# A change to a kernel

A Trainium2 kernel in raw Bass. Each change is traced through the code before it is run; then its result is given, and at the end why.

## The inputs

From the reference program:

~~~python
D_MODEL = 1024
BATCH = 1
SEQ = 256
DEPTH = 2
DEC_BATCH = 8
DEC_SEQ = 1
PAST_LEN = 2048
PAGE_SIZE = 128
N_EVEN = (DEPTH + 1) // 2
N_ODD = DEPTH // 2
ALPHA = (2 * DEPTH) ** 0.25
BETA = (8 * DEPTH) ** -0.25
LN_EPS = 1e-5
MIX_WIDTH = D_MODEL
A_HEADS = 4
A_DK = 128
A_DV = 128
A_WIDTH = A_HEADS * A_DV
A_CHUNK = 64
B_WIDTH = MIX_WIDTH - A_WIDTH
POOL_SIZES = (2, 4, 8, 16)
B_GROUPS = len(POOL_SIZES)
B_GW = B_WIDTH // B_GROUPS
POOL_CTX = max(POOL_SIZES) - 1
IN_A_WIDTH = 2 * A_HEADS * A_DK + 2 * A_WIDTH + B_WIDTH
C_HEADS = 16
C_KV_HEADS = 2
C_GROUP = C_HEADS // C_KV_HEADS
C_HD = 64
WINDOW = 128
C_SCALE = C_HD ** -0.5
IN_C_WIDTH = (C_HEADS + 2 * C_KV_HEADS) * C_HD
N_MEM = 256
M_HEADS = 4
M_HD = D_MODEL // M_HEADS
M_SCALE = M_HD ** -0.5
PEER_HEADS = 8
N_KEYS = 128
N_EXPERTS = N_KEYS * N_KEYS
PEER_DQ = 256
PEER_TOPK = 16
PEER_BLOCK = 128
kernel_name = 'hybrid_hgrn2_pool_swa_peer_step'
F32 = jnp.float32
~~~

The reference program's inputs, by name, type and shape:

~~~text
x_prompt: float32 [1, 256, 1024]
x_sample: float32 [8, 1, 1024]
mem_prompt: float32 [1, 256, 1024]
state_hgrn: float32 [1, 8, 4, 128, 128]
state_pool: float32 [1, 8, 15, 512]
cache_swa_k: float32 [1, 8, 128, 2, 64]
cache_swa_v: float32 [1, 8, 128, 2, 64]
cache_mem_k: float32 [2, 8, 256, 4, 256]
cache_mem_v: float32 [2, 8, 256, 4, 256]
w_in_a: float32 [1, 1024, 2560]
hgrn_gamma: float32 [2, 512]
hgrn_norm_g: float32 [1, 512]
pool_w: float32 [1, 4, 128, 128]
pool_scale: float32 [1, 512]
w_out_a: float32 [1, 1024, 1024]
w_in_c: float32 [1, 1024, 1280]
attn_sinks: float32 [1, 16]
w_out_c: float32 [1, 1024, 1024]
mem_wq: float32 [2, 1024, 1024]
mem_wkv: float32 [2, 1024, 2048]
mem_wo: float32 [2, 1024, 1024]
peer_wq: float32 [2, 1024, 2048]
peer_subkeys: float32 [2, 8, 2, 128, 128]
peer_u: float32 [2, 16384, 1024]
peer_v: float32 [2, 16384, 1024]
ln_g: float32 [2, 3, 1024]
ln_b: float32 [2, 3, 1024]
~~~

## The kernel

This version passes the check below. Parts that the changes do not touch are left out, as marked.

~~~python
from contextlib import ExitStack
import concourse.bass as bass
from concourse import mybir
F32 = mybir.dt.float32
F32R = mybir.dt.float32r
U32 = mybir.dt.uint32
ALU = mybir.AluOpType
ACT = mybir.ActivationFunctionType
AX = mybir.AxisListType.X
P = 128
D = 1024
DC = D // P
TP = 256
# ... lines 14 to 20 left out
BLK = 16
# ... lines 22 to 32 left out
NKEYS = 128
LOWEST = -3.0e38
SLOTS = 4
HC = DC // 2
KEYS_LATER = 3
C_ID, C_ONE, C_MEAN, C_HEAD, C_IOTA = (n * P for n in range(5))
# ... lines 39 to 44 left out
        step = Step(nc, io, top)
# ... lines 46 to 60 left out
class Step:
    def __init__(self, nc, io, top):
        self.nc, self.io = nc, io
        self.sb = lambda name, shape, dt=F32, ctx=top: ctx.enter_context(nc.sbuf_tensor(name, shape, dt))
        self.ring, self.ring_lo = self.pair("slab_ring", [P, SLOTS, D], "slab_ring_lo", [P, SLOTS, DC, P])
# ... lines 66 to 80 left out
        self.u_split = nc.alloc_semaphore("u_half_slab_split")
# ... lines 82 to 104 left out
    def pair(self, name, shape, name_r, shape_r, ctx=None):
# ... lines 106 to 113 left out
    ones = property(lambda s: s.const[:, C_ONE:C_ONE + P])
# ... lines 115 to 153 left out
    def slab(self, n):
        return self.ring[:, n % SLOTS, :].rearrange("p (c m) -> p c m", c=DC)
# ... lines 156 to 171 left out
    def load_constants(self):
        nc, io = self.nc, self.io
        x_ready = [self.sem(f"x_half_loaded{g}") for g in range(2)]
        with nc.Block("constants", no_gpsimd_drain=True) as block:
# ... lines 176 to 190 left out
            def _(act):
                for g, cs in enumerate(halves):
                    act.wait_ge(x_ready[g], 16)
                    nc.scalar.activation(xh[:, cs], self.x[:, cs], ACT.Copy).then_inc(x_split, 1)
# ... lines 195 to 213 left out
def split_high(step, act, n):
    nc, k = step.nc, step.split_number[n]
    step.wait_slab(act, n)
    for g in range(2):
# ... lines 218 to 223 left out
        nc.scalar.activation(step.slab_hi[:, (k + 1) % 2, cs], step.slab(n)[:, cs], ACT.Copy).then_inc(step.slab_hi_ready, 1)
def split_low(step, engine, n, halves):
    nc, k = step.nc, step.split_number[n]
    for g in halves:
        cs = slice(g * HC, (g + 1) * HC)
        engine.wait_ge(step.slab_hi_ready, 2 * k + g + 1)
        (nc.gpsimd if engine is nc.gpsimd else nc.vector).tensor_tensor(
            step.ring_lo[:, n % SLOTS, cs], step.slab(n)[:, cs], step.slab_hi[:, (k + 1) % 2, cs].bitcast(F32),
            ALU.subtract).then_inc(step.slab_lo_ready[g], 1)
def slabs_split(step, pool, n, halves=(0,)):
    for g in halves:
        pool.wait_ge(step.slab_lo_ready[g], step.split_number[n] + 1)
def product(step, pe, n, bank, s_part=None, operand=None, width=T, between=None):
# ... lines 237 to 240 left out
    for c in range(DC):
        if c % HC == 0:
            pe.wait_ge(step.slab_lo_ready[c // HC], k + 1)
# ... lines 244 to 247 left out
        last = nc.tensor.matmul(out, wl[:, c, :], xh[:, c, :], start=False, stop=(c == DC - 1))
# ... lines 249 to 255 left out
class Fold:
    def __init__(self, step, layer, which, count, room):
        self.step, self.layer, self.which, self.count = step, layer, which, count
# ... lines 259 to 282 left out
        self.read = step.sem(f"query_chunk_read_{tag}")
        self.corrected = step.sem(f"query_chunk_corrected_{tag}")
    bank = staticmethod(lambda k: (k + 3) % QUERY_BANKS)
# ... lines 286 to 290 left out
        step, nc = self.step, self.step.nc
# ... lines 292 to 313 left out
    def scalar(self, act, result, scale, after):
        step, nc = self.step, self.step.nc
        hi = step.operand[0]
        split_high(step, act, self.base)
        for c in range(DC):
            nc.scalar.activation(hi[:, c, :], step.mixed[:, c, :], ACT.Copy).then_inc(self.mixed_hi, 1)
        nc.scalar.activation(step.later[:, 0, :, T:TX], step.ln[:, self.sub].rearrange("p w c -> p c w"),
                             ACT.Copy).then_inc(self.mixed_hi, 1)
# ... lines 322 to 330 left out
        def columns(k):
            act.wait_ge(step.product_done, step.product_count(self.query + k))
            nc.scalar.activation(self.columns[:, k, :], step.ps[:, self.bank(k), T:TX], ACT.Copy,
# ... lines 334 to 364 left out
    def vector(self, dve, result, scale, after):
        step, nc = self.step, self.step.nc
        hi, lo = step.operand
        for c in range(DC):
            dve.wait_ge(self.mixed_hi, c + 1)
            nc.vector.tensor_tensor(lo[:, c, :], step.mixed[:, c, :], hi[:, c, :].bitcast(F32),
                                    ALU.subtract).then_inc(self.mixed_lo, 1)
            if c == HC - 1:
                split_low(step, dve, self.base, (1,))
        dve.wait_ge(self.mixed_hi, DC + 1)
        nc.vector.tensor_tensor(step.later[:, 1, :, T:TX], step.ln[:, self.sub].rearrange("p w c -> p c w"),
                                step.later[:, 0, :, T:TX].bitcast(F32), ALU.subtract)
        split_low(step, dve, self.base + 1, (1,))
        scaled = lambda j: (dve.wait_ge(self.scaled_hi, j + 1),
                            nc.vector.scalar_tensor_tensor(out=step.later[:, 1, j, 0:T], in0=step.x[:, j, :], scalar=self.g(j),
                                                           in1=step.later[:, 0, j, 0:T].bitcast(F32), op0=ALU.mult,
                                                           op1=ALU.subtract).then_inc(self.scaled_lo, 1))
# ... lines 382 to 393 left out
        for j in range(DC):
            nc.vector.tensor_tensor(step.x[:, j, :], step.x[:, j, :], mean, ALU.subtract).then_inc(self.centred, 1)
# ... lines 396 to 425 left out
        step, nc = self.step, self.step.nc
# ... lines 427 to 465 left out
def out_and_peer_query(step, layer, big, qT, keys, keys_ready):
    nc, io = step.nc, step.io
    NQ = 2 * PH
    L = f"_{layer}"
    flat = big[:].rearrange("p n t -> p (n t)")
    fold = Fold(step, layer, 1, NQ, flat)
    step.rstd = flat[:, 16 * T:17 * T]
    xh, xl = step.operand
    result = lambda k: qT[:, k, :]
    with nc.Block(f"out_cross_{layer}", no_gpsimd_drain=True) as block:
# ... lines 476 to 488 left out
        def _(act):
            def normed(n):
                j = n - 1
                if 0 <= j < DC:
# ... lines 493 to 496 left out
                    nc.scalar.activation(xh[:, j, :], step.x[:, j, :], ACT.Copy).then_inc(s_xh, 1)
            fold.scalar(act, result, 1.0, normed)
        @block.vector
        def _(dve):
            def scaled_and_low(n):
# ... lines 502 to 504 left out
                if 0 <= j < DC:
                    dve.wait_ge(s_xh, j + 1)
                    nc.vector.tensor_tensor(xl[:, j, :], step.x[:, j, :], xh[:, j, :].bitcast(F32), ALU.subtract)
# ... lines 508 to 512 left out
def memory_product(step, pe, n, k, mem, bank, s_read, early=2):
# ... lines 514 to 517 left out
    w = step.slab(n)
# ... lines 519 to 528 left out
def memory_copy(step, act, n, k, bank, s_read):
    nc = step.nc
    act.wait_ge(step.product_done, step.product_count(n))
    if k < DC:
        nc.scalar.activation(step.mem_k[:, k, :], step.ps[:, bank, 0:NMEM], ACT.Copy).then_inc(s_read, 1)
    else:
        out = step.mem_v[:, :, (k - DC) * P:(k - DC + 1) * P]
        nc.scalar.activation(out, step.ps[:, bank, 0:NMEM].rearrange("p (m f) -> p m f", m=NMEM // P),
                             ACT.Copy).then_inc(s_read, 1)
class MemoryProducts:
    def __init__(self, step, layer, base, mem, bank):
        self.step, self.base, self.mem, self.bank_of = step, base, mem, bank
        self.values_T = None
        self.read = step.sem(f"memory_chunk_copied{layer}")
# ... lines 543 to 559 left out
    def copy(self, act, k):
        step, nc = self.step, self.step.nc
        act.wait_ge(step.product_done, step.product_count(self.base + k))
        if k < DC:
            nc.scalar.activation(step.mem_k[:, k, :], self.bank(k)[:, 0:NMEM], ACT.Copy).then_inc(self.read, 1)
        else:
            nc.scalar.activation(self.values_T[:, k % 2, :], self.bank(k)[:, 0:NMEM], ACT.Copy).then_inc(self.copied, 1)
    def copy_transposed(self, act, k):
        if k < DC:
            return
        step, nc = self.step, self.step.nc
        act.wait_ge(self.turned, k - DC + 1)
        out = step.mem_v[:, :, (k - DC) * P:(k - DC + 1) * P]
        nc.scalar.activation(out, self.bank(k)[:, NMEM:2 * NMEM].rearrange("p (m f) -> p m f", m=NMEM // P),
                             ACT.Copy).then_inc(self.read, 1)
def hgrn_pool_mixer(step, layer):
# ... lines 576 to 579 left out
    with ExitStack() as ctx:
        def sb(name, shape, c=ctx, dt=F32):
            return step.sb(name, shape, dt, ctx=c)
# ... lines 583 to 604 left out
        with ExitStack() as c1, nc.Block("mixer_in", no_gpsimd_drain=True) as block:
# ... lines 606 to 637 left out
            def _(act):
# ... lines 639 to 642 left out
                for j, what in enumerate(order):
# ... lines 644 to 651 left out
                    elif what == "i":
                        nc.scalar.activation(vi[:, h * TP:(h + 1) * TP], bank[:, 0:TP], ACT.Copy)
                        nc.scalar.activation(vi[:, NP + h * TS:NP + (h + 1) * TS], bank[:, TP:T],
                                             ACT.Copy).then_inc(s_cp, 1)
                    else:
                        nc.scalar.activation(u_ext[:, h, CTX:CTX + TP], bank[:, 0:TP], ACT.Copy)
                        nc.scalar.activation(s_ext[:, h, :, CTX], bank[:, TP:T], ACT.Copy).then_inc(s_cp, 1)
            @block.vector
            def _(dve):
# ... lines 661 to 663 left out
                link(nc.vector.tensor_tensor(lbt[:, 1:3, :], gam[:], lbt[:, 0:1, :].to_broadcast([P, 2, H4]),
                                             ALU.subtract))
# ... lines 666 to 671 left out
                for j, what in enumerate(order):
                    if j + 2 < 20:
                        split_low(step, dve, base + j + 2, (1,))
                    if j >= N_SIG:
                        continue
                    dve.wait_ge(s_sig, j + 2)
                    h, sj = j % 4, sig[:, j % 2, :]
                    for lo, hi, a, b in ((0, TP, h * TP, (h + 1) * TP), (TP, T, NP + h * TS, NP + (h + 1) * TS)):
                        if what == "f":
                            last = nc.vector.tensor_scalar(fg[:, a:b], sj[:, lo:hi], oml[:, h:h + 1], lb[:, h:h + 1],
                                                           ALU.mult, ALU.add)
                        else:
                            dst = qs if what == "q" else sg
                            last = nc.vector.tensor_tensor(dst[:, a:b], sj[:, lo:hi], ps[:, j % 4, lo:hi], ALU.mult)
# ... lines 686 to 688 left out
        with ExitStack() as ctx2:
# ... lines 690 to 706 left out
            with ExitStack() as c1, nc.Block("mixer_lags", no_gpsimd_drain=True) as block:
# ... lines 708 to 727 left out
                HALF = NP // BLK // 2
# ... lines 729 to 733 left out
                def _(pe):
                    def spread(k):
# ... lines 736 to 740 left out
                        nc.tensor.matmul(ps[:, 6, :], step.ones,
# ... lines 742 to 755 left out
                    for j in range(BLK):
# ... lines 757 to 759 left out
                        for half in range(2):
                            w = HALF * LAG[j]
                            last = nc.tensor.matmul(ps[:, 2 * (j % 2) + half, 0:w], step.ones,
# ... lines 763 to 784 left out
                def _(pool):
# ... lines 786 to 790 left out
                    def decay_state(quarter):
                        cs = slice(quarter * NS // 4, (quarter + 1) * NS // 4)
# ... lines 793 to 797 left out
                    for part in range(2):
                        cs = slice(part * NS // 2, (part + 1) * NS // 2)
# ... lines 800 to 822 left out
                def _(dve):
# ... lines 824 to 827 left out
                    for h in range(H4):
                        cols = slice(h * TP, (h + 1) * TP)
# ... lines 830 to 835 left out
                    nc.vector.tensor_tensor(blocks(kd[:]), ends, cb, ALU.subtract).then_inc(s_kd, 1)
# ... lines 837 to 841 left out
                    def difference(j):
                        if j >= 3:
                            dve.wait_ge(s_pr, j - 1)
                        nc.vector.tensor_tensor(packed(dif, j), cb[:, :, j:], cb[:, :, :LAG[j]],
                                                ALU.subtract).then_inc(s_dif, 1)
# ... lines 847 to 891 left out
            with ExitStack() as c1, nc.Block("mixer_chain", no_gpsimd_drain=True) as block:
# ... lines 893 to 920 left out
                def _(pe):
                    def transposes(tile):
# ... lines 923 to 925 left out
                        for which, src in enumerate((kd, vi)):
                            for h in range(H4):
                                cols = slice(h * TP + tile * P, h * TP + (tile + 1) * P)
# ... lines 929 to 969 left out
                def _(act):
                    def evict(g):
                        first = P if g == 0 else 0
# ... lines 973 to 975 left out
                        nc.scalar.activation(inter[:, g % 2, first:], ps[:, 2 + g % 2, first:], ACT.Copy).then_inc(s_ev, 1)
                    for n in range(NBLK):
# ... lines 978 to 980 left out
                        nc.scalar.activation(tok_k[:, n % 2, :], ps[:, 5, :], ACT.Copy,
# ... lines 982 to 985 left out
                    nc.scalar.activation(rows_s[:], ps[:, 7, 0:P], ACT.Copy).then_inc(s_sr, 1)
                    evict(QUADS - 1)
                @block.vector
                def _(dve):
                    def add_inter(g):
                        first = 1 if g == 0 else 0
                        dve.wait_ge(s_iT, g + 1)
                        y = ps[:, 2 + g % 2, :].rearrange("p (n h t) -> p h n t", n=4, h=H4)[:, :, first:, 0:BLK]
                        o = out_h[:, 0:NP].rearrange("p (h n t) -> p h n t", h=H4, t=BLK)[:, :, 4 * g + first:4 * g + 4, :]
                        nc.vector.tensor_tensor(o, o, y, ALU.add).then_inc(s_ia, 1)
                    for n in range(NBLK):
# ... lines 997 to 999 left out
                        for h in range(H4):
# ... lines 1001 to 1003 left out
                            else:
# ... lines 1005 to 1007 left out
                                end = h * TP + (n + 1) * BLK - 1
                                ins = nc.vector.scalar_tensor_tensor(
                                    out=state[:, (n + 1) % 3, h, :], in0=state[:, n % 3, h, :],
                                    scalar=ecum[:, end:end + 1], in1=ps[:, n % 2, h * P:(h + 1) * P],
# ... lines 1012 to 1020 left out
        with ExitStack() as c1, nc.Block("mixer_gate", no_gpsimd_drain=True) as block:
# ... lines 1022 to 1037 left out
            def _(pool):
                src, first = u_ext, 0
                for lev in range(H4):
                    shift = 1 << lev
                    first += shift
# ... lines 1043 to 1045 left out
                    nc.gpsimd.tensor_tensor(dst[:, lev:, first:], src[:, lev:, first:],
                                            src[:, lev:, first - shift:CTX + TP - shift], ALU.add).then_inc(s_win, 1)
# ... lines 1048 to 1051 left out
                nc.gpsimd.tensor_tensor(pooled[:, :, 0:TP], pooled[:, :, 0:TP], u_ext[:, :, CTX:],
                                        ALU.subtract).then_inc(s_pool, 1)
# ... lines 1054 to 1065 left out
            def _(act):
# ... lines 1067 to 1071 left out
                for g in range(H4):
                    act.wait_ge(s_py, g + 1)
                    nc.scalar.activation(step.mixed[:, H4 + g, :], ps[:, 4 + g, 0:T], ACT.Copy, scale=psc[:, g:g + 1])
            @block.vector
            def _(dve):
# ... lines 1077 to 1081 left out
                nc.vector.tensor_tensor(pooled[:, :, TP:T], sums[:], s_ext[:, :, :, CTX],
                                        ALU.subtract).then_inc(s_pool, 1)
# ... lines 1084 to 1086 left out
                for h in range(H4):
                    for lo, hi, a, b in ((0, TP, h * TP, (h + 1) * TP), (TP, T, NP + h * TS, NP + (h + 1) * TS)):
                        nc.vector.scalar_tensor_tensor(out=step.mixed[:, h, lo:hi], in0=out_h[:, a:b],
                                                       scalar=ng[:, h:h + 1], in1=sg[:, a:b],
                                                       op0=ALU.mult, op1=ALU.mult)
def window_mixer(step, layer):
    nc, io, ps = step.nc, step.io, step.ps
    base = step.used
    with ExitStack() as ctx:
        def sb(name, shape, c=ctx, dt=F32):
            return step.sb(name, shape, dt, ctx=c)
# ... lines 1098 to 1104 left out
        mem, mem_lo = step.pair("memory_T1", [P, DC, NMEM], "memory_lo1", [P, DC, NMEM], ctx)
        mem_hi = sb("memory_hi1", [P, DC, NMEM], ctx, F32R)
# ... lines 1107 to 1115 left out
        with nc.Block("window_in", no_gpsimd_drain=True) as block:
# ... lines 1117 to 1130 left out
            def _(dve):
                for j in range(1, 14):
                    split_low(step, dve, base + j, (1,))
                    if j >= 10:
                        cs = slice(2 * (j - 10), 2 * (j - 9))
                        dve.wait_ge(s_mh, j - 9)
                        nc.vector.tensor_tensor(mem_lo[:, cs], mem[:, cs], mem_hi[:, cs].bitcast(F32), ALU.subtract)
# ... lines 1138 to 1144 left out
            def _(act):
                split_high(step, act, base + 1)
                for j in range(12):
                    split_high(step, act, base + j + 2)
                    if j >= 8:
                        cs = slice(2 * (j - 8), 2 * (j - 7))
                        act.wait_ge(late, 32)
                        nc.scalar.activation(mem_hi[:, cs], mem[:, cs], ACT.Copy).then_inc(s_mh, 1)
                    act.wait_ge(step.product_done, step.product_count(base + j))
                    if j < 8:
                        ins = nc.scalar.activation(step.q[:, j, :], ps[:, j % 4, 0:T], ACT.Copy, scale=HD ** -0.5)
                    elif j < 10:
                        ins = nc.scalar.activation(kT[:, j - 8, :], ps[:, j % 4, 0:T], ACT.Copy)
                    else:
                        ins = nc.scalar.activation(v_T[:, j - 10, :], ps[:, j % 4, 0:T], ACT.Copy)
# ... lines 1160 to 1162 left out
        with ExitStack() as c1, nc.Block("window_prompt", no_gpsimd_drain=True) as block:
# ... lines 1164 to 1184 left out
            def _(pool):
# ... lines 1186 to 1190 left out
                for e in range(2):
                    rows = slice(e * HD, (e + 1) * HD)
# ... lines 1193 to 1210 left out
            def _(pe):
                def scores(h):
                    e, j, kv = h % 2, h // 2, h // (HEADS_C // KV)
                    rows = slice(e * HD, (e + 1) * HD)
# ... lines 1215 to 1257 left out
            def _(dve):
# ... lines 1259 to 1261 left out
                def head_scores(h):
# ... lines 1263 to 1268 left out
                    for t, (lo, hi) in enumerate(QK):
                        last = nc.vector.tensor_reduce(neg[:, b, t:t + 1], sc[:, b, lo:hi], AX, ALU.max, negate=True)
                    link(last)
                    nc.vector.tensor_scalar(neg[:, b, :], neg[:, b, :], nsnk[:, h:h + 1], None, ALU.min).then_inc(s_m, 1)
                def head_rest(h):
# ... lines 1274 to 1277 left out
                    for t, (lo, hi) in enumerate(QK):
                        last = nc.vector.tensor_scalar(sc[:, b, lo:hi], sc[:, b, lo:hi], den[:, b, t:t + 1], None, ALU.mult)
                    last.then_inc(s_p, 1)
                def head_out(h):
                    e = h % 2
                    rows = slice(e * HD, (e + 1) * HD)
# ... lines 1284 to 1297 left out
            def _(act):
                def head_exp(h):
# ... lines 1300 to 1303 left out
                    for t, (lo, hi) in enumerate(QK):
                        nc.scalar.activation(sc[:, b, lo:hi], sc[:, b, lo:hi], ACT.Exp, bias=neg[:, b, t:t + 1],
                                             accum_out=den[:, b, t:t + 1])
                    nc.scalar.activation(esk[:, b, :], neg[:, b, :], ACT.Exp, bias=snk[:, h:h + 1]).then_inc(s_e, 1)
                def head_copy(h):
# ... lines 1309 to 1311 left out
                    nc.scalar.activation(pt[:, h % 2, :], ps[:, 2 + h % 2, 0:3 * P], ACT.Copy).then_inc(s_pt, 1)
                for h in range(HEADS_C):
                    head_exp(h)
                    if h == 0:
                        for kv in range(KV):
                            act.wait_ge(s_vT, kv + 1)
                            nc.scalar.activation(vt[:, :, kv, :], ps[:, 4 + kv, 0:TP].rearrange("p (a b) -> p a b", a=2),
                                                 ACT.Copy).then_inc(s_vc, 1)
                            nc.scalar.activation(vs[:, kv, :], ps[0:TS, 4 + kv, TP:TP + P], ACT.Copy).then_inc(s_vc, 1)
# ... lines 1321 to 1330 left out
        with ExitStack() as c1, nc.Block("window_sample", no_gpsimd_drain=True) as block:
# ... lines 1332 to 1374 left out
            def _(act):
# ... lines 1376 to 1381 left out
                nc.scalar.activation(own, ps[:, 2, 0:P].rearrange("p (a w r) -> p a w r", w=4, r=8), ACT.Copy).then_inc(s_pc, 1)
                act.wait_ge(s_o, 1)
                nc.scalar.activation(rows_o[:], ps[:, 3, 0:P], ACT.Copy).then_inc(s_or, 1)
            @block.vector
            def _(dve):
# ... lines 1387 to 1397 left out
                for e in range(2):
                    rows = slice(e * HD, (e + 1) * HD)
                    nc.vector.tensor_copy(dst[rows, :, :, TP:T], o[rows, :, e])
def cross_attention(step, layer):
    nc, io, ps = step.nc, step.io, step.ps
    base = step.used
    L = f"_{layer}"
    ck, cv = step.cache
    NR = P // MH
    with ExitStack() as ctx:
        own = step.own[:, 0:TS * MH * 2 * NR]
        own_row = bass.AP(step.own, 0, [step.own[:].ap[0], [MH * 2 * NR + 1, TS], [2 * NR, MH], [NR, 2]])
        with ExitStack() as c1, nc.Block("cross_attention" + L, no_gpsimd_drain=True) as block:
# ... lines 1411 to 1413 left out
            sm = step.sb("cross_small" + L, [P, 2, 2, 2], ctx=c1)
            ss = step.sb("cross_sample_p" + L, [P, NMEM], ctx=c1)
            ssm = step.sb("cross_sample_small" + L, [P, 2], ctx=c1)
# ... lines 1417 to 1534 left out
            def _(act):
# ... lines 1536 to 1543 left out
                def head_copy(h):
# ... lines 1545 to 1547 left out
                    nc.scalar.activation(pt[:, h % 2].rearrange("p a b -> p (a b)"), ps[:, 2 + h % 2, :],
                                         ACT.Copy).then_inc(s_pt, 1)
                act.wait_ge(s_zero, 1)
                nc.scalar.activation(own_row, step.q[:, :, TP:T].rearrange("p (h c) b -> p b h c", h=MH),
                                     ACT.Copy).then_inc(s_sq, 1)
# ... lines 1553 to 1563 left out
                nc.scalar.activation(own_row, ps[:, 7, 256:512].rearrange("p (c h r) -> p r h c", c=2, h=MH)[:, 0:TS],
                                     ACT.Copy).then_inc(s_sy, 1)
                head_copy(3)
                act.wait_ge(s_vs, 1)
                nc.scalar.activation(ss[:], ps[:, 6, 0:MHD], ACT.Copy).then_inc(s_so, 1)
# ... lines 1569 to 1609 left out
def peer(step, layer):
    nc, io, ps = step.nc, step.io, step.ps
    L = f"_{layer}"
    with ExitStack() as ctx:
        big = step.sb("expert_activations" + L, [P, NKEYS, T], ctx=ctx)
        rows = step.sb("decoded_expert_rows" + L, [P, 2, TOPK // 2], U32, ctx=ctx)
        gates = step.sb("decoded_gates" + L, [P, TOPK // 2], ctx=ctx)
        flat = big[:].rearrange("p n t -> p (n t)")
        end = NKEYS * T
        qT = flat[:, end - 2 * PH * T:].rearrange("p (k t) -> p k t", t=T)
        scratch = flat[:, end - 2 * PH * T - 8192:end - 2 * PH * T]
        keys_ready = step.sem("subkeys_ready" + L)
        out_and_peer_query(step, layer, big, qT, scratch[:, 0:2 * PH * P], keys_ready)
        peer_up(step, layer, big, qT, scratch, keys_ready, rows, gates)
        peer_down(step, layer, big, rows, gates)
PLAIN = 48
# ... lines 1626 to 1631 stand in the diff
def groups_after(n):
    return range(groups_before(n), groups_before(n + 1))
def peer_up(step, layer, big, qT, scratch, keys_ready, row_index, row_gate):
    nc, io, ps = step.nc, step.io, step.ps
    L = f"_{layer}"
    base = step.used
    ub = step.slabs[base][1]
    keys = scratch[:, 0:2 * PH * P].rearrange("p (k n) -> p k n", n=P)
# ... lines 1640 to 1649 left out
    NB = 3
    GBANKS = 6
    with ExitStack() as c1, nc.Block("peer_up" + L, no_gpsimd_drain=True) as block:
        hi = step.sb("u_hi" + L, [P, 4, HC, P], F32R, ctx=c1)
        pick = step.sb("selections" + L, [P, 3, 3, P], ctx=c1)
        pick_s = step.sb("decoded_selections" + L, [P, 3, TOPK], ctx=c1)
        row_f = step.sb("decoded_rows_float" + L, [P, 2, TOPK], ctx=c1)
        token_of = step.sb("decoded_token" + L, [P, TS], ctx=c1)[:]
# ... lines 1658 to 1663 stand in the diff
        s_hi = step.sem("u_hi_ready" + L)
        s_g = step.sem("up_product_read" + L)
        s_sc = step.sem("routing_scores_ready" + L)
        s_sr = step.sem("routing_scores_read" + L)
        s_pad = step.sem("decoded_queries_placed" + L)
        s_rt = step.sem("routing_done" + L)
        s_e = step.sem("gate_exp_ready" + L)
        s_w = step.sem("gates_ready" + L)
# ... lines 1672 to 1682 left out
        def _(sp):
            with sp.Fori(1, NKEYS // SLOTS) as i:
                for s in range(SLOTS):
                    sp.wait_ge(step.u_product, half_done(SLOTS * i + s - SLOTS, 1))
                    sp.dma_start(step.ring[:, s, :], io["u"][layer * P + SLOTS * i + s]).then_inc(step.slab_ready[s], 16)
            step.loaded = base + NKEYS
            step.load_until(sp, base + NKEYS + SLOTS)
        def ready(i):
# ... lines 1691 to 1706 stand in the diff
            def scores(t):
                a, b = TILES[t]
                if t:
                    pe.wait_ge(s_sr, t)
                else:
                    pe.wait_ge(keys_ready, 16)
                for k in range(2 * PH):
                    last = nc.tensor.matmul(ps[0:b - a, 2 + k // 4, (k % 4) * P:(k % 4 + 1) * P], qT[:, k, a:b], keys[:, k, :],
                                            start=True, stop=True)
                last.then_inc(s_sc, 1)
            def decoded_scores():
                pe.wait_ge(s_sr, 2)
                pe.wait_ge(s_pad, 1)
                for q in range(2):
                    for m in range(4):
                        for group in range(4):
                            k = 2 * (4 * (group % 2) + m) + q
# ... lines 1724 to 1730 stand in the diff
                for g in range(2):
                    pe.wait_ge(step.u_split, 2 * (ub + SLOTS * i + s) + g + 1)
# ... lines 1733 to 1738 stand in the diff
                                                stop=(c == DC - 1))
                    last.then_inc(step.u_product, 1)
            def transposes(t):
                a, b = TILES[t]
                pe.wait_ge(s_w, t + 1)
                for w in range(3):
                    last = nc.tensor.transpose(ps[:, 2 + t, w * P:w * P + b - a], pick[0:b - a, t, w, :],
# ... lines 1746 to 1758 left out
            for s in range(SLOTS):
                up(0, s, True)
            for t, (first, end) in enumerate(((SLOTS, 8), (8, 28), (28, PLAIN))):
                if t == 1:
                    scores(1)
                elif t == 2:
                    decoded_scores()
                with pe.Fori(first // SLOTS, end // SLOTS) as i:
# ... lines 1767 to 1773 stand in the diff
                for g in groups_after(n):
# ... lines 1775 to 1787 stand in the diff
            def gelu_in_parts(n):
                gated = GROUP * groups_before(n)
                if gated == 0:
                    gelu(n // SLOTS, n % SLOTS)
                    return
                bank, kth = ps[:, n % 2, :], n - FIRST_GATED
                act.wait_ge(step.u_product, half_done(n, 1))
# ... lines 1795 to 1798 left out
            def store_gates(n, g):
                act.wait_ge(s_gp, g + 1)
                nc.scalar.activation(big[:, n + 1:NKEYS, g * GROUP:(g + 1) * GROUP],
                                     ps[:, 2 + g % GBANKS, :].rearrange("p (k n) -> p n k", k=GROUP)[:, n + 1:NKEYS, :],
                                     ACT.Copy).then_inc(s_gc, 1)
            def one_hot_columns(g):
# ... lines 1805 to 1811 left out
                nc.scalar.activation(cols[g % NB], cols[g % NB], ACT.Relu, scale=-1.0,
                                     bias=step.ones[:, 0:1]).then_inc(s_c, 1)
            nc.scalar.preload_act_table(ACT.Gelu_apprx_tanh)
            for s in range(2):
                for g in range(2):
                    high(0, s, g, first=True)
            with act.Fori(0, PLAIN // SLOTS) as i:
                for s in range(SLOTS):
                    ahead = (i, s + 2) if s < 2 else (i + 1, s - 2)
                    high(*ahead, 0)
                    gelu(i, s)
                    high(*ahead, 1)
            act.wait_ge(s_rt, 3)
            for w in (pick[:, 0, 2, :], pick[:, 1, 2, :], pick_s[:, 2, :]):
                nc.scalar.activation(w, w, ACT.Exp).then_inc(s_e, 1)
# ... lines 1827 to 1836 stand in the diff
                for g in groups_after(n):
                    store_gates(n, g)
                    if g % 2 == 0 and g + NB < GROUPS:
                        one_hot_columns(g + NB)
        @block.vector
        def _(dve):
            link = lambda ins, wait=True: step.link(dve, "vector", ins, wait)
            rest = take(2 * PH * P).rearrange("p (k n) -> p k n", n=P)
# ... lines 1845 to 1853 left out
            def route(t, heads, score, chosen):
                NQ, H = 2 * heads, slice(0, heads)
# ... lines 1856 to 1890 left out
                nc.vector.tensor_tensor(chosen(2).rearrange("p (h n) -> p h n", h=heads), best[:, H],
                                        best[:, H, 0:1].to_broadcast([P, heads, TOPK]), ALU.subtract)
# ... lines 1893 to 1923 left out
            link(nc.vector.scalar_tensor_tensor(out=row_f[:, 0, :], in0=pick_s[:, 1, :], scalar=float(NKEYS), in1=pick_s[:, 0, :],
                                                op0=ALU.mult, op1=ALU.add))
            link(nc.vector.scalar_tensor_tensor(out=row_f[:, 1, :], in0=pick_s[:, 0, :], scalar=float(NKEYS), in1=pick_s[:, 1, :],
                                                op0=ALU.mult, op1=ALU.add))
            link(nc.vector.tensor_scalar(row_f[:, 1, :], row_f[:, 1, :], float(TS), token, ALU.mult, ALU.add))
            if layer:
                link(nc.vector.tensor_scalar(row_f[:, 0, :], row_f[:, 0, :], float(layer * NKEYS * NKEYS), None, ALU.add))
            dve.wait_ge(s_w, 3)
            for r in range(2):
                lanes, some = slice(64 * r, 64 * r + 64), slice(8 * r, 8 * r + 8)
                nc.vector.tensor_copy(row_index[lanes], row_f[lanes, :, some])
                nc.vector.tensor_copy(row_gate[lanes, :], pick_s[lanes, 2, some])
# ... lines 1936 to 1940 left out
            def one_hots(g):
# ... lines 1942 to 1948 left out
                for k in range(GROUP):
                    token = slice(g * GROUP + k, g * GROUP + k + 1)
# ... lines 1951 to 1960 left out
            for n in range(PLAIN, NKEYS):
# ... lines 1962 to 1970 left out
    step.used += NKEYS
FIRST_GATED = next(n for n in range(NKEYS) if groups_before(n))
OWN_AT, VALUES_AT, SUM_FROM, UNROLLED = 10, (12, 18), 22, 32
def peer_down(step, layer, big, row_index, row_gate):
    nc, io, ps = step.nc, step.io, step.ps
    L = f"_{layer}"
    base = step.used
    vb = step.slabs[base][1]
    HALF = D // 2
# ... lines 1980 to 1982 left out
    dense = room[:, 0:NKEYS * TS]
# ... lines 1984 to 1993 left out
    with ExitStack() as c1, nc.Block("peer_down" + L, no_gpsimd_drain=True) as block:
        hi, lo = (part[:].rearrange("p c t -> p (c t)")[:, 0:4 * HALF].rearrange("p (b f) -> p b f", b=4)
                  for part in step.operand)
        wh = step.sb("w_hi" + L, [P, 2, TP], F32R, ctx=c1)
        wl = step.sb("w_lo" + L, [P, 2, TP], F32R, ctx=c1)
        got = step.sb("gathered_rows" + L, [P, NB, D], ctx=c1)
        s_hi = step.sem("v_hi_ready" + L)
# ... lines 2001 to 2023 left out
        def _(sp):
            sp.wait_ge(s_dense, 1)
            sp.dma_start(step.hidden, dense).then_inc(s_out, 16)
            with sp.Fori(1, NKEYS // SLOTS) as i:
# ... lines 2028 to 2030 left out
            step.loaded = base + NKEYS
            step.load_until(sp, base + NKEYS + SLOTS)
# ... lines 2033 to 2051 left out
        def _(act):
            def high(i, s, first):
                n = SLOTS * i + s
                act.wait_ge(step.slab_ready[s], 16 * (base // SLOTS + 1) + 16 * i)
                for g in range(2):
                    if not (first and s < 2):
                        act.wait_ge(s_y, 2 * n + g - 3)
                    if g:
                        nc.scalar.activation(wh[:, s % 2, :], big[:, n, 0:TP], ACT.Copy).then_inc(s_wh, 1)
                    nc.scalar.activation(hi[:, (2 * s + g) % 4, :], step.ring[:, s, g * HALF:(g + 1) * HALF],
                                         ACT.Copy).then_inc(s_hi, 1)
            nc.scalar.activation(dense.rearrange("p (n t) -> p n t", t=TS), big[:, :, TP:T], ACT.Copy).then_inc(s_dense, 1)
            for n in range(UNROLLED):
                high(n // SLOTS, n % SLOTS, n < SLOTS)
                if n == SUM_FROM:
                    act.wait_ge(s_val, NG // NB)
                    for g in range(2):
                        nc.scalar.activation(got[:, 0, g * HALF:(g + 1) * HALF], ps[:, 6 + g, :], ACT.Copy).then_inc(s_part, 1)
                for r in range(6):
                    if n == TOKENS_AT[r] + 1:
# ... lines 2072 to 2074 left out
                        nc.scalar.activation(z[t][:, g * HALF:(g + 1) * HALF], ps[0:b - a, 5, :], ACT.Copy).then_inc(s_xc, 1)
# ... lines 2076 to 2079 left out
            with act.Fori(UNROLLED // SLOTS, NKEYS // SLOTS) as i:
                for s in range(SLOTS):
                    high(i, s, False)
        @block.vector
        def _(dve):
            def low(i, s):
                n = SLOTS * i + s
                for g in range(2):
                    if g:
                        dve.wait_ge(s_wh, n + 1)
                        nc.vector.tensor_tensor(wl[:, s % 2, :], big[:, n, 0:TP], wh[:, s % 2, :].bitcast(F32),
                                                ALU.subtract).then_inc(s_wl, 1)
                    dve.wait_ge(s_hi, 2 * n + g + 1)
                    buf = (2 * s + g) % 4
                    nc.vector.tensor_tensor(lo[:, buf, :], step.ring[:, s, g * HALF:(g + 1) * HALF],
                                            hi[:, buf, :].bitcast(F32), ALU.subtract).then_inc(step.v_split, 1)
            for n in range(UNROLLED):
# ... lines 2097 to 2121 left out
                if n == UNROLLED - 1:
                    dve.wait_ge(s_std, 1)
                    link(nc.vector.reciprocal(std, std))
                    link(nc.vector.tensor_scalar(z[2], z[2], mv[:, 0:1], std, ALU.subtract, ALU.mult))
            with dve.Fori(UNROLLED // SLOTS, NKEYS // SLOTS) as i:
# ... lines 2127 to 2129 left out
        def _(pe):
            def down(i, s, first, final):
# ... lines 2132 to 2134 left out
                for g in range(2):
                    pe.wait_ge(step.v_split, 2 * (vb + n) + g + 1)
                    buf = (2 * s + g) % 4
                    for t in range(2):
                        bank, ts = ps[:, 2 * t + g, :], slice(t * P, (t + 1) * P)
                        nc.tensor.matmul(bank, wh[:, b, ts], hi[:, buf, :], start=first, stop=False)
                        nc.tensor.matmul(bank, wl[:, b, ts], hi[:, buf, :], start=False, stop=False)
                        last = nc.tensor.matmul(bank, wh[:, b, ts], lo[:, buf, :], start=False, stop=final)
# ... lines 2143 to 2158 left out
            def token_transposes(r):
# ... lines 2160 to 2162 left out
                for k in range(HC):
                    last = nc.tensor.transpose(ps[0:b - a, 5, k * P:(k + 1) * P], step.x[:, g * HC + k, a:b], step.ident)
# ... lines 2165 to 2173 left out
            with pe.Fori(UNROLLED // SLOTS, NKEYS // SLOTS - 1) as i:
                for s in range(SLOTS):
                    down(i, s, False, False)
            for s in range(SLOTS):
                down(NKEYS // SLOTS - 1, s, False, s == SLOTS - 1)
    step.used += NKEYS
    token_norm(step, layer, z, small, step.used if layer + 1 < LAYERS else None)
TOKEN_TILES = ((0, P), (P, TP), (TP, T))
def token_norm(step, layer, z, small, next_slab):
    nc, io, ps = step.nc, step.io, step.ps
    L = f"_{layer}"
    sub = layer * 3 + 2
    HALF = D // 2
    halves = [slice(g * HALF, (g + 1) * HALF) for g in range(2)]
    xh, xl = step.operand
    bank = lambda j: ps[:, (4 + j) % 8, 0:T]
# ... lines 2190 to 2193 left out
    with nc.Block("peer_norm" + L, no_gpsimd_drain=True) as block:
# ... lines 2195 to 2212 left out
        def _(dve):
# ... lines 2214 to 2224 left out
            def normed(t):
# ... lines 2226 to 2228 left out
                for g in range(2):
                    nc.vector.tensor_scalar(z[t][:, halves[g]], z[t][:, halves[g]], mv[:, 0:1], std, ALU.subtract,
# ... lines 2231 to 2239 left out
            def low(c):
                dve.wait_ge(s_ha, c + 1)
                nc.vector.tensor_tensor(xl[:, 2 * c + 1, :], step.x[:, 2 * c + 1, :], xh[:, 2 * c + 1, :].bitcast(F32), ALU.subtract)
# ... lines 2243 to 2254 left out
        def _(pe):
            for j in range(HC):
                nc.tensor.transpose(bank(j)[:, TP:T], z[2][:, j * P:(j + 1) * P], step.ident[0:TS, 0:TS])
            pe.wait_ge(s_z, 4)
            for j in range(HC, DC):
                nc.tensor.transpose(bank(j)[:, TP:T], z[2][:, j * P:(j + 1) * P], step.ident[0:TS, 0:TS])
            for t in range(2):
                for j in range(DC):
                    if j % HC == 0:
                        pe.wait_ge(s_zn, 2 * t + j // HC + 1)
# ... lines 2265 to 2268 left out
        def _(act):
# ... lines 2270 to 2276 left out
            for c in range(DC // 2):
# ... lines 2278 to 2280 left out
                if next_slab is not None:
                    act.wait_ge(s_xv, c + 1)
                    nc.scalar.activation(xh[:, j + 1, :], step.x[:, j + 1, :], ACT.Copy).then_inc(s_ha, 1)
        @block.gpsimd
        def _(pool):
# ... lines 2286 to 2288 left out
            for c in range(DC // 2):
                pool.wait_ge(s_hv, c + 1)
                nc.gpsimd.tensor_tensor(xl[:, 2 * c, :], step.x[:, 2 * c, :], xh[:, 2 * c, :].bitcast(F32),
                                        ALU.subtract).then_inc(s_xl, 1)
# ... lines 2293 to 2302 left out
def _constants():
# ... lines 2304 to 2307 left out
    c[:, C_BLK:C_END] = np.kron(np.eye(P // BLK), np.ones((BLK, 1)))
# ... lines 2309 to 2317 left out
    scan = np.ones((P, TP), np.float32)
# ... lines 2319 to 2324 left out
def kernel(**inputs):
# ... lines 2326 to 2349 left out
    first = (part, [wc[:, :nq]] + dup)
    outs = (a["w_out_a"][0], a["w_out_c"][0])
    cols = []
    for layer in range(LAYERS):
        cols += [*first[layer], a["mem_wkv"][layer], outs[layer], a["mem_wq"][layer], a["mem_wo"][layer],
# ... lines 2355 to 2392 left out
~~~

## The check

Each version is built for the chip and then run in the instruction-level simulator with its race detector on. The run must end, and the outputs must be finite and agree with the reference within bounds. A version can fail by a data race, a semaphore race, a deadlock, NaN or inf, wrong values, a read of memory that it has not written, or a refusal by the build. The simulator fills memory that was never written with NaN and refuses most reads of bytes that still belong to an earlier tile.

## Change 1, to the kernel above

~~~diff
--- before.py
+++ after.py
@@ -1626,6 +1626,7 @@
 GROUP = 4
 GROUPS = TP // GROUP
 FIRST_GROUPS = PLAIN + 4
+WHOLE = (SLOTS - 1, 1)
 LAST_GROUPS = NKEYS - 6
 def groups_before(n):
     return min(GROUPS, max(0, (n - FIRST_GROUPS) * GROUPS // (LAST_GROUPS - FIRST_GROUPS)))
@@ -1658,6 +1659,7 @@
         rows2 = step.sb("one_hot_rows" + L, [P, 2, GROUP, P], ctx=c1)
         cols2 = step.sb("one_hot_columns" + L, [P, 2, GROUP, P], ctx=c1)
         den = step.sb("gate_sums" + L, [P, 3, PH], ctx=c1)
+        left_whole = step.sb("half_slabs_left_whole" + L, [P, 1], ctx=c1)
         late = pick[:].rearrange("p a b n -> p (a b n)")
         rows = [rows2[:, 0], rows2[:, 1], late[:, 0:GROUP * P].rearrange("p (k n) -> p k n", k=GROUP)]
         cols = [cols2[:, 0], cols2[:, 1], late[:, GROUP * P:2 * GROUP * P].rearrange("p (k n) -> p k n", k=GROUP)]
@@ -1691,16 +1693,20 @@
             return 16 * (base // SLOTS + 1) + 16 * i
         @block.gpsimd
         def _(pool):
-            def split(i, s):
+            def split(i, s, plain):
                 for g in range(2):
                     pool.wait_ge(s_hi, 2 * (SLOTS * i + s) + g + 1)
                     buf = (2 * s + g) % 4
+                    if plain and (s, g) == WHOLE:
+                        nc.gpsimd.tensor_tensor(left_whole[:], step.ones[:, 0:1], step.ones[:, 0:1], ALU.subtract).then_inc(step.u_split, 1)
+                        continue
                     nc.gpsimd.tensor_tensor(step.ring_lo[:, s, g * HC:(g + 1) * HC, :],
                                             step.slab(s)[:, g * HC:(g + 1) * HC, :], hi[:, buf].bitcast(F32),
                                             ALU.subtract).then_inc(step.u_split, 1)
-            with pool.Fori(0, NKEYS // SLOTS) as i:
-                for s in range(SLOTS):
-                    split(i, s)
+            for plain, (first, end) in ((True, (0, PLAIN)), (False, (PLAIN, NKEYS))):
+                with pool.Fori(first // SLOTS, end // SLOTS) as i:
+                    for s in range(SLOTS):
+                        split(i, s, plain)
             pool.wait_ge(step.u_split, 2 * (ub + NKEYS))
         @block.tensor
         def _(pe):
@@ -1724,7 +1730,7 @@
                             last = nc.tensor.matmul(ps[32 * group:32 * group + 32, 2, q * P:(q + 1) * P], padded[:, k, :],
                                                     keys[:, k, :], start=(m == 0), stop=(m == 3))
                 last.then_inc(s_sc, 1)
-            def up(i, s, first):
+            def up(i, s, first, plain=True):
                 if not (first and s < 2):
                     pe.wait_ge(s_g, SLOTS * i + s - 1)
                 bank = ps[:, s % 2, 0:T]
@@ -1733,6 +1739,10 @@
                     buf = (2 * s + g) % 4
                     for k in range(HC):
                         c = g * HC + k
+                        if plain and (s, g) == WHOLE:
+                            last = nc.tensor.matmul(bank, step.slab(s)[:, c, :], step.x[:, c, :], start=(c == 0),
+                                                    stop=(c == DC - 1))
+                            continue
                         nc.tensor.matmul(bank, hi[:, buf, k, :], xh[:, c, :], start=(c == 0), stop=False)
                         nc.tensor.matmul(bank, hi[:, buf, k, :], xl[:, c, :], start=False, stop=False)
                         last = nc.tensor.matmul(bank, step.ring_lo[:, s, c, :], xh[:, c, :], start=False,
@@ -1767,7 +1777,7 @@
                     for s in range(SLOTS):
                         up(i, s, False)
             for n in range(PLAIN, NKEYS):
-                up(n // SLOTS, n % SLOTS, False)
+                up(n // SLOTS, n % SLOTS, False, False)
                 if n == PLAIN + 1:
                     for tile in range(2):
                         transposes(tile)
@@ -1775,13 +1785,15 @@
                     gates(g)
         @block.scalar
         def _(act):
-            def high(i, s, g, first=False):
+            def high(i, s, g, first=False, plain=True):
                 if g == 0:
                     act.wait_ge(step.slab_ready[s], ready(i))
                 if not first:
                     act.wait_ge(step.u_product, half_done(SLOTS * i + s - 2, g))
                 buf = (2 * s + g) % 4
-                nc.scalar.activation(hi[:, buf], step.slab(s)[:, g * HC:(g + 1) * HC, :], ACT.Copy).then_inc(s_hi, 1)
+                some = slice(0, 1) if plain and (s, g) == WHOLE else slice(0, P)
+                nc.scalar.activation(hi[:, buf, :, some], step.slab(s)[:, g * HC:(g + 1) * HC, some],
+                                     ACT.Copy).then_inc(s_hi, 1)
             def gelu(i, s):
                 act.wait_ge(step.u_product, half_done(SLOTS * i + s, 1))
                 nc.scalar.activation(big[:, SLOTS * i + s, :], ps[:, s % 2, 0:T], ACT.Gelu_apprx_tanh).then_inc(s_g, 1)
@@ -1827,10 +1839,10 @@
             nc.scalar.preload_act_table(ACT.Gelu_apprx_tanh)
             for n in range(PLAIN, NKEYS):
                 if n + 2 < NKEYS:
-                    high((n + 2) // SLOTS, (n + 2) % SLOTS, 0)
+                    high((n + 2) // SLOTS, (n + 2) % SLOTS, 0, plain=False)
                 gelu_in_parts(n)
                 if n + 2 < NKEYS:
-                    high((n + 2) // SLOTS, (n + 2) % SLOTS, 1)
+                    high((n + 2) // SLOTS, (n + 2) % SLOTS, 1, plain=False)
                 if n == FIRST_GROUPS - 1:
                     act.wait_ge(s_sel, 2)
                     one_hot_columns(1)
~~~

### Trace

1. The diff, hunk by hunk.
 - Constants: `WHOLE = (3, 1)` is added, naming slot 3, half 1.
 - `peer_up` allocation: `left_whole`, [P, 1] F32, is added in `c1`.
 - Pool: `split` gains `plain`. For (3, 1) it writes `left_whole` from `ones - ones`, increments `u_split` and skips the subtraction. The one loop 0..32 becomes 0..12 plain and 12..32 not plain.
 - PE: `up` gains `plain`. For (3, 1) four matmuls take `step.slab(s)[:, c, :]` against `step.x[:, c, :]` into bank 1, columns 0:T, replacing twelve matmuls.
 - PE tail: n = 48..127 passes plain=False.
 - ACT: `high` gains `plain`. For (3, 1) it copies only column 0 of each chunk into `hi[:, 3]`.
 - ACT tail: both `high` calls pass plain=False.

2. Do the three engines agree on which halves are whole?
 - Pool: trips 0..11 cover n = 0..47 plain, so the whole halves are n = 3, 7, ..., 47. Trips 12..31 cover n = 48..127 with none.
 - PE: `up(0, s, True)` covers n = 0..3 with the default plain=True. The Fori ranges 1..2, 2..7 and 7..12 cover n = 4..47, also plain. The unrolled tail covers 48..127, not plain.
 - ACT: the prologue does slots 0 and 1. Loop trip i reaches slot 3 only from s = 1, as `(i, s + 2)`, giving n = 4i+3. At i = 11 that is 47. Its s = 2 and s = 3 give (12, 0) and (12, 1), which are n = 48 and 49 and never slot 3. The tail starts at n + 2 = 50 and reaches slot 3 first at 51 with plain=False.
 The sets agree: 12 whole halves on each engine.

3. Semaphore counts.
 - `s_hi`: every `high` still ends in one `.then_inc(s_hi, 1)`. Pool waits for 2n+g+1; for (3, 1) of trip 0 that is 8, and for n = 47 it is 96.
 - `u_split`: the new branch has its own `.then_inc(step.u_split, 1)` before `continue`. After n = 3 it stands at 2·ub+8, which is what PE waits for with n = 3, g = 1. After n = 127 it is 2(ub+128), the value in Pool's closing wait.
 - `u_product`: `last.then_inc(step.u_product, 1)` follows the k loop. In the new branch `last` is assigned before `continue`, so it belongs to the c = 7 matmul.
 No count changes.

4. PE now reads the slab itself. Is the load ordered before it, and the next load after it?
 For n = 3, g = 1, ACT waited for `slab_ready[3]` at g = 0 and later incremented `s_hi`. Pool waited for that and then incremented `u_split`, and PE waits for that. The chain DMA, ACT, Pool, PE holds by completion increments. At the other end SP runs `sp.wait_ge(step.u_product, half_done(SLOTS * i + s - SLOTS, 1))` before it refills slot s, and that increment now sits on the last matmul that reads the slab. ACT's one-column read finished before Pool's increment, so it is covered too. For n = 47 the refill is n = 51, under the same wait. The body of `half_done` is left out, but its use and the increments are unchanged.

5. Does the slab still hold the raw weights when PE reads it?
 `pair` is left out, so `ring_lo` may share bytes with `ring`. If it does, Pool's subtraction overwrites the slab in place. In the new branch Pool skips exactly chunks 4..7 of slot 3, and its g = 0 instruction writes chunks 0..3 only. Chunks 4..7 stay raw. If the memories are separate, the slab is untouched anyway. Either layout gives PE the full fp32 weights.

6. Stale or unwritten bytes in `hi[:, 3]`: who reads them?
 Buffer 3 serves (1, 1) and (3, 1). After the one-column write for n = 3, PE and Pool both branch away from `hi` for that half. The next reader is n = 5, g = 1, after ACT writes all P columns again. At the boundary, n = 47 writes one column, n = 49 writes fully as slot 1, and n = 51 writes fully because plain=False. ACT's write for n = 3 comes after `half_done(1, 1)`, so PE has finished n = 1, and PE had waited for Pool's read of it. That buffer is clean.

7. Is `step.x` what `xh + xl` represent?
 In `out_and_peer_query`, `xh` is a Copy of `step.x[:, j, :]` and `xl` is x minus `xh`, both after normalisation. `token_transposes` in `peer_down` later reads `step.x` again, so it stays live through `peer_up`. No printed line of `peer_up` writes it. The x writes and this read are in different Blocks. The width is T, since `later[:, 1, j, 0:T]` is paired with `step.x[:, j, :]`, so the output 0:T fits. The lines that allocate scratch are left out; they are not guessed at.

8. The accumulation group in bank 1 for n = 3.
 The c = 0 `hi` × `xh` matmul has start=True. The c = 0..3 matmuls that follow accumulate. In the new branch `start=(c == 0)` is False for c = 4..7, and stop is True at c = 7. The Trainium skill (PSUM) states that a matmul without the first flag adds where the bit is set; the same T columns on all 128 partitions were set by c = 0. The product sum x·w over chunks 4..7 in fp32 replaces a three-term split of the same product, so values stay within bounds.

9. Operand legality.
 Both operands of the new matmul are F32, as in `scores`, which multiplies `qT` by `keys`. The output lies in one PSUM bank. The group mixes fp32r and fp32 matmuls; the Trainium skill does not say that this is forbidden. Pool's new instruction has two [P, 1] F32 SBUF inputs and an SBUF output. ACT's source and destination are both [P, 4, 1] in SBUF.

10. Is `left_whole` racing with itself?
 It has one writer and no reader. Between n = 3 and n = 7, Pool waits for `s_hi` of (7, 1). ACT gave that after `half_done(5, 1)`, which PE reached only after the `u_split` increments through n = 3. Successive writes are therefore ordered by completion. The last write, n = 47, is covered before the Block ends by the closing `u_split` wait. Its inputs come from the constant `ones`, written long before.

11. Bank use by gelu.
 PE still waits for `s_g` at SLOTS·i+s−1 before it reuses a bank, and ACT's gelu waits for the half-1 `u_product`. Slower fp32 matmuls lengthen PE's use of the bank but change no order. Could ACT and PE block each other? At i, s = 1, `high(i, 3, 1)` waits for product (4i+1, 1), the one `gelu(i, 1)` has just waited for, so no cycle arises.

12. Space: the growth is one 4-byte column per partition plus any padding. The total cannot be formed from the printed lines.

13. Weighing. No fault was found. The riskiest new access is PE's direct read of slot 3, chunks 4..7. It is closed in front by `pe.wait_ge(step.u_split, 2 * (ub + SLOTS * i + s) + g + 1)` and behind by SP's wait on `u_product`. What remains is the unseen handling of a mixed-type group, unseen writes to `step.x`, and SBUF room. The forecast is a pass.

Verdict before the run: it passes the check (chance of passing: 85 in 100).

### Result

The version passed the check. It also gave the right result on a Trainium2 chip.

## Why change 1 passed

A near version read memory that it had not written, or went out of bounds:

~~~text
RuntimeError: Attempt to read data for sbuf tensor slab_ring (id: 6) accessed memory that's potentially conflicting with
  - slab_ring_lo_49 (line 108, 
~~~

From that version to this one:

~~~diff
--- before.py
+++ after.py
@@ -1660,4 +1660,5 @@
         cols2 = step.sb("one_hot_columns" + L, [P, 2, GROUP, P], ctx=c1)
         den = step.sb("gate_sums" + L, [P, 3, PH], ctx=c1)
+        left_whole = step.sb("half_slabs_left_whole" + L, [P, 1], ctx=c1)
         late = pick[:].rearrange("p a b n -> p (a b n)")
         rows = [rows2[:, 0], rows2[:, 1], late[:, 0:GROUP * P].rearrange("p (k n) -> p k n", k=GROUP)]
@@ -1697,7 +1698,9 @@
                     pool.wait_ge(s_hi, 2 * (SLOTS * i + s) + g + 1)
                     buf = (2 * s + g) % 4
-                    some = slice(0, 1) if plain and (s, g) == WHOLE else slice(0, P)
-                    nc.gpsimd.tensor_tensor(step.ring_lo[:, s, g * HC:(g + 1) * HC, some],
-                                            step.slab(s)[:, g * HC:(g + 1) * HC, some], hi[:, buf, :, some].bitcast(F32),
+                    if plain and (s, g) == WHOLE:
+                        nc.gpsimd.tensor_tensor(left_whole[:], step.ones[:, 0:1], step.ones[:, 0:1], ALU.subtract).then_inc(step.u_split, 1)
+                        continue
+                    nc.gpsimd.tensor_tensor(step.ring_lo[:, s, g * HC:(g + 1) * HC, :],
+                                            step.slab(s)[:, g * HC:(g + 1) * HC, :], hi[:, buf].bitcast(F32),
                                             ALU.subtract).then_inc(step.u_split, 1)
             for plain, (first, end) in ((True, (0, PLAIN)), (False, (PLAIN, NKEYS))):
~~~

The risky access is PE's new read of `step.slab(s)[:, c, :]` for slot 3, chunks 4 to 7, where it used to read `hi` and `ring_lo`. The near version's message shows that `slab_ring` and `slab_ring_lo` overlap. A Pool write through `ring_lo` therefore takes bytes away from the slab.

The near version still made such a write, with `some = slice(0, 1)`: column 0 of those four chunks. PE then read all columns through `slab_ring`, and the simulator refused bytes that belonged to `slab_ring_lo_49`. The message shown does not name the reading instruction; PE's new matmul is the likely one. By the code, column 0 would have held only the low remainder, so the refusal marks a real fault; no chip run of that version is shown here.

In this version the branch `if plain and (s, g) == WHOLE:` writes `left_whole` and continues. In the plain trips Pool's other write to slot 3 covers only chunks 0 to 3. The substitute instruction still increments `u_split`, so PE's wait counts hold, and SP refills the slot only after `u_product` from the last matmul. The deciding rule, that the simulator refuses most reads of bytes last given to an overlapping tensor, comes from the message and the stated check.

The trace in hindsight. The forecast was right. Step 5 decided it: Pool leaves chunks 4 to 7 of slot 3 unwritten, so the slab stays raw under either layout. Recounted: whole halves are n = 3, 7, ..., 47, twelve on each engine; Pool waits for `s_hi` 8 at n = 3 and 96 at n = 47; `u_split` stands at 2·ub+8 after n = 3.

Step 5 left the layout open because `pair` is left out; the near message settles that the two overlap. Steps 7 and 12 also rested on left-out lines. The pass settles the room in SBUF and, for this build, the accumulation group of mixed types in steps 8 and 9; the chip run gave the right result too.

To carry over. When a consumer is switched to read the original of a buffer that is split in place, check that no producer still writes even one column through the overlapping name, and that the substitute instruction keeps the semaphore count.
